# A change to a kernel

A Trainium2 kernel in raw Bass. Each change is traced through the code before it is run; then its result is given, and at the end why.

## The inputs

From the reference program:

~~~python
D_MODEL = 1024
BATCH = 1
SEQ = 256
DEPTH = 4
DEC_BATCH = 8
DEC_SEQ = 4
PAST_LEN = 2048
PAGE_SIZE = 128
N_MIXERS = 3
LAYER_MIXER = tuple(i % N_MIXERS for i in range(DEPTH))
N_GDN = LAYER_MIXER.count(0)
N_MLA = LAYER_MIXER.count(1)
N_MLSTM = LAYER_MIXER.count(2)
GDN_HEADS = D_MODEL // 128
GDN_DK = 128
GDN_DV = 128
GDN_CONV = 4
GDN_CHUNK = 64
GDN_QKV = GDN_HEADS * (2 * GDN_DK + GDN_DV)
GDN_Z = GDN_HEADS * GDN_DV
MLA_HEADS = D_MODEL // 128
MLA_NOPE = 128
MLA_ROPE = 64
MLA_V = 128
MLA_Q_RANK = 3 * D_MODEL // 8
MLA_KV_RANK = D_MODEL // 4
MLA_SCALE = (MLA_NOPE + MLA_ROPE) ** -0.5
ROPE_THETA = 10000.0
Q_BLOCK = 128
ML_HEADS = 4
ML_DK = D_MODEL // (2 * ML_HEADS)
ML_DV = D_MODEL // ML_HEADS
ML_CHUNK = 64
ML_QK = ML_HEADS * ML_DK
ML_V = ML_HEADS * ML_DV
D_FF = ((8 * D_MODEL // 3 + 127) // 128) * 128
EPS = 1e-6
kernel_name = 'hybrid_gdn_mla_mlstm_macaron_step'
~~~

The reference program's inputs, by name, type and shape:

~~~text
x_prompt: float32 [1, 256, 1024]
x_sample: float32 [8, 4, 1024]
state_gdn_S: float32 [2, 8, 8, 128, 128]
state_gdn_conv: float32 [2, 8, 3, 3072]
cache_mla_latent: float32 [1, 160, 128, 256]
cache_mla_rope: float32 [1, 160, 128, 64]
state_mlstm_C: float32 [1, 8, 4, 128, 256]
state_mlstm_n: float32 [1, 8, 4, 128]
state_mlstm_m: float32 [1, 8, 4]
page_table: int32 [8, 16]
norm_gains: float32 [4, 6, 1024]
w_ffn_up: float32 [4, 2, 1024, 5632]
w_ffn_down: float32 [4, 2, 2816, 1024]
gdn_w_in: float32 [2, 1024, 4112]
gdn_conv_w: float32 [2, 4, 3072]
gdn_a_log: float32 [2, 8]
gdn_dt_bias: float32 [2, 8]
gdn_norm_w: float32 [2, 128]
gdn_w_out: float32 [2, 1024, 1024]
mla_w_in: float32 [1, 1024, 704]
mla_q_norm: float32 [1, 384]
mla_kv_norm: float32 [1, 256]
mla_w_uq: float32 [1, 384, 1536]
mla_w_ukv: float32 [1, 256, 2048]
mla_w_out: float32 [1, 1024, 1024]
mlstm_w_in: float32 [1, 1024, 3080]
mlstm_i_bias: float32 [1, 4]
mlstm_f_bias: float32 [1, 4]
mlstm_w_out: float32 [1, 1024, 1024]
~~~

## The kernel

This version passes the check below. Parts that the changes do not touch are left out, as marked.

~~~python
from contextlib import ExitStack
import numpy as np
import concourse.bass as bass
from concourse import mybir
F32 = mybir.dt.float32
F32R = mybir.dt.float32r
I32 = mybir.dt.int32
ALU = mybir.AluOpType
ACT = mybir.ActivationFunctionType
AX = mybir.AxisListType
P = 128
D = 1024
KC = D // P
SEQ = 256
NB, NT = 8, 4
NS = NB * NT
T = SEQ + NS
# ... lines 18 to 23 left out
CH = 64
HG = 8
MH = 8
LH = 4
# ... lines 28 to 35 left out
UNIT = 2048
NRAW = 4
NSPL = 2
def tables():
# ... lines 40 to 57 left out
    add = lambda keep: np.where(keep, 0.0, NEG).astype(np.float32)
    below = lambda l, r, c: (r // (2 << l) == c // (2 << l)) & (r >> l & 1 > 0) & (c >> l & 1 == 0)
    gdn = [("mask", np.concatenate([add(ck <= ci), add(ck < ci)], axis=1)),
           ("smask", np.concatenate([add(same_seq & (st_k <= st_i)), add(same_seq & (st_k < st_i))], axis=1)),
           ("first", (below(0, ci, ck) | (ck == ci)).astype(np.float32)),
# ... lines 63 to 88 left out
    base = [("ident", np.eye(P, dtype=np.float32)), ("turn", np.eye(P, CH, dtype=np.float32)), ("ones", np.ones((P, P), np.float32))]
    return {"c_base": pack(base), "c_gdn": pack(gdn), "c_mla": pack(mla), "c_mlstm": pack(mls)}
SIGNALS = {
# ... lines 92 to 102 left out
    "mla": dict(
# ... lines 104 to 107 left out
        a_csq=3, a_act_seq=2, a_croot=2, a_cq_hi=3, a_q_evac=4, a_v=4, a_ql=1, a_p=8, a_pt=8, a_o_hi=8,
        a_ev_a=40, a_ev_d=40, a_sp=8, a_spt=8, a_own_p=1, a_ce=1, a_wkt=4, a_cqn=3, a_ckv=1, a_cq_split=3, a_dve_seq=35,
        a_kr=1, a_q_cos=4, a_q=4, a_k=4, a_qz=1, a_qr2=1, a_olt=1, a_olf=2, a_s_hi=1,
        a_tok=1, a_pm=8, a_max=8, a_pn=8, a_o_low=8, a_o_split=1, a_own_m=1, a_own_s=1, a_smax=8,
# ... lines 112 to 121 stand in the diff
    ),
}
MIXERS = ("gdn", "mla", "mlstm")
DOWN_K = (6, 6, 5, 5)
# ... lines 126 to 166 left out
def trunk(nc, a, subs):
# ... lines 168 to 182 left out
    def sem(name):
        name = place[here[0]][name][0] if name in place.get(here[0], {}) else name
        if name not in sems:
            sems[name] = ctx.enter_context(nc.semaphore(name))
        return sems[name]
    def before(name):
        return place[here[0]][name][1] if name in place.get(here[0], {}) else 0
    def once(eng, name, v):
        eng.wait_ge(sem(name), v + before(name))
    with ctx:
        raw = [sb(f"raw{s}", [P, UNIT]) for s in range(NRAW)]
        split_at = nc.sbuf_base
        w_hi = [sb(f"w_hi{s}", [P, UNIT], F32R) for s in range(NSPL)]
        w_lo = [sb(f"w_lo{s}", [P, UNIT], F32R) for s in range(NSPL)]
        x = sb("x", [P, KC, T])
        xn_at = nc.sbuf_base
        xn_hi = sb("xn_hi", [P, KC, T], F32R)
        xn_lo = sb("xn_lo", [P, KC, T], F32R)
        base = sb("base", [P, 2 * P + CH])
        ident, swapped, ones = base[:, 0:P], base[:, CH:CH + P], base[:, P + CH:2 * P + CH]
# ... lines 203 to 209 left out
        psum = ctx.enter_context(nc.psum_tensor("psum", [P, 8, 512], F32))
# ... lines 211 to 221 left out
        hi_ready, lo_ready, unit_used = sem("hi_ready"), sem("lo_ready"), sem("unit_used")
# ... lines 223 to 232 left out
        def slot(u, i=0):
            return (u + sum(e + 2 <= u + (0 if isinstance(i, int) else 4) for e in entries)) % NSPL
# ... lines 235 to 243 left out
        def wview(buf, u):
            _, k, n = units[u]
            return buf[:, 0:k * n].rearrange("p (k n) -> p k n", k=k)
# ... lines 247 to 249 left out
        def sp_unit(sp, u):
            if u >= NRAW:
                sp.wait_ge(lo_ready, u - NRAW + 1)
            sp.dma_start(wview(raw[u % NRAW], u), units[u][0]).then_inc(raw_in[u % NRAW], 16)
        def act_split(act, u, i=0):
            if u >= NU:
                return
            act.wait_ge(raw_in[u % NRAW], 16 * i + 16 * (u // NRAW + 1))
            last_use = u - 2 if isinstance(i, int) and u - 2 in entries else u - NSPL + 1
            if last_use > 0:
                act.wait_ge(unit_used, 4 * i + last_use)
            act.activation(wview(w_hi[slot(u, i)], u), wview(raw[u % NRAW], u), ACT.Copy).then_inc(hi_ready, 1)
        def dve_split(dve, u, i=0):
            if u >= NU:
                return
            dve.wait_ge(hi_ready, 4 * i + u + 1)
            dve.tensor_tensor(wview(w_lo[slot(u, i)], u), wview(raw[u % NRAW], u),
                              wview(w_hi[slot(u, i)], u).bitcast(F32), ALU.subtract).then_inc(lo_ready, 1)
        def pe_unit(pe, u, outs, hi, lo, start, stop, i=0, ready=None, late=0, leave=None):
            _, nk, n = units[u]
            pe.wait_ge(lo_ready, 4 * i + u + 1)
            wh, wl = wview(w_hi[slot(u, i)], u), wview(w_lo[slot(u, i)], u)
# ... lines 272 to 285 left out
            last.then_inc(unit_used, 1)
        def second_of(n):
            return ubase[n] + 1 if n < NSUB and subs[n][0] == "ffn" else None
        def act_second(act, n):
            u = second_of(n)
            if u is not None:
                act.wait_ge(raw_in[u % NRAW], 16 * (u // NRAW + 1))
                act.activation(wview(second_hi, u), wview(raw[u % NRAW], u), ACT.Copy).then_inc(second_hi_ready, 1)
# ... lines 294 to 303 left out
        H = KC // 2
        cuts = lambda n: KC if n < NSUB and subs[n][0] == "ffn" else H
        entered = lambda n: sum(cuts(m) for m in range(n))
        half_used = sem("half_used")
        squares_before = lambda q: H * q + q // 2
        def pe_sum_squares(pe, q, i):
# ... lines 310 to 312 left out
            if i == H - 1:
# ... lines 314 to 318 left out
        def pool_sums(pool, q):
            done, chunks = steps_before(q), range(2, H if q % 2 == 0 else H - 1)
            pool.wait_ge(sq_ready, squares_before(q) + (2 if q % 2 else H))
# ... lines 322 to 328 left out
        def pe_filled(pe, u, bank, count):
            pe.wait_ge(hi_ready, u + 1)
            buf = w_hi[slot(u)]
# ... lines 332 to 336 left out
        def pe_leave_part(pe, n):
            pe.wait_ge(y_copied, H * n + 1)
            pe.wait_ge(sq_sum, summed(2 * n + 1))
            pe.matmul(psum[:, 1, 0:T], ones, sq_total, start=True, stop=False)
        def pe_leave_sums(pe, n):
            for k in range(2 * H - 2, 2 * H):
                pe.wait_ge(sq_ready, squares_before(2 * n + 1) + k - H + 2)
# ... lines 344 to 356 left out
        def act_pre(act, n):
            for i in range(H):
# ... lines 359 to 361 left out
            for i in range(H):
                act.wait_ge(f_ready, H * nmix[n] + i + 1)
                act.activation(xn_hi[:, 2 * i:2 * i + 2, :], fbuf[:, i % 2], ACT.Copy).then_inc(xhi_ready, 1)
        def act_pre_ffn(act, n):
# ... lines 366 to 368 left out
            for k in range(KC):
                act.wait_ge(x_ready, entered(n) + k + 1)
                act.activation(xn_hi[:, k, :], x[:, k, :], ACT.Copy, scale=gain(l, g, k)).then_inc(xhi_ready, 1)
# ... lines 372 to 377 left out
        def dve_low_x(dve, n, k):
            l, g = subs[n][1], pre_gain(subs[n])
            dve.wait_ge(xhi_ready, entered(n) + k + 1)
            dve.scalar_tensor_tensor(out=xn_lo[:, k, :], in0=x[:, k, :], scalar=gain(l, g, k),
                                     in1=xn_hi[:, k, :].bitcast(F32), op0=ALU.mult, op1=ALU.subtract).then_inc(xlo_ready, 1)
            if k == 1:
                if n == 0:
                    dve_second(dve, 0)
                dve.tensor_copy(eps_t[:, 3:4], eps_t[:, 0:1]).then_inc(lo_ready, 1)
# ... lines 387 to 393 left out
        def dve_pre(dve, n):
# ... lines 395 to 400 left out
            for i in range(H + 1):
                if i < H:
# ... lines 403 to 408 left out
                if i > 0:
                    dve.wait_ge(xhi_ready, entered(n) + i)
                    dve.tensor_tensor(xn_lo[:, 2 * i - 2:2 * i, :], fbuf[:, (i - 1) % 2],
                                      xn_hi[:, 2 * i - 2:2 * i, :].bitcast(F32), ALU.subtract).then_inc(xlo_ready, 1)
        def xn(part):
            return lambda k: part[:, k, :]
        def x_chunks(pe, n):
            return lambda k: pe.wait_ge(xlo_ready, entered(n) + k // 2 + 1) if k % 2 == 0 else None
        def dve_take_y(dve, n, i):
            l, g = subs[n][1], post_gain(subs[n])
            for k in (2 * i, 2 * i + 1):
                dve.wait_ge(sq_ready, squares_before(2 * n + 1) + i + 1 + (i == H - 1) * (k % 2))
                last = dve.tensor_scalar(y[:, k, :], psum[:, k, 0:T], gain(l, g, k), None, ALU.mult)
            last.then_inc(y_copied, 1)
        def act_square_y(act, n, i, u):
            if i == H - 1:
                act.wait_ge(half_used, n + 1)
                act.activation(sq[:, 2 * i, :], psum[:, 2 * i, 0:T], ACT.Square).then_inc(sq_ready, 1)
                act.wait_ge(unit_used, u + 1)
                act.activation(sq[:, 2 * i + 1, :], psum[:, 2 * i + 1, 0:T], ACT.Square).then_inc(sq_ready, 1)
                return
            act.wait_ge(unit_used, u + 1)
            act.activation(sq[:, 2 * i:2 * i + 2, :], psum[:, 2 * i:2 * i + 2, 0:T], ACT.Square).then_inc(sq_ready, 1)
        def dve_update(dve, n):
            dve.wait_ge(r_ready, 2 * n + 2)
            t = sem("x_term")
            def chunk(i):
                w_ = KC // cuts(n + 1)
                c = slice(w_ * i, w_ * i + w_)
                dve.tensor_tensor(y[:, c, :], y[:, c, :], rr[:, 1:2, :].to_broadcast([P, w_, T]), ALU.mult).then_inc(t, 1)
# ... lines 439 to 446 stand in the diff
        silu_done, h_done, hhi_done, hlo_done = sem("silu_done"), sem("h_done"), sem("hhi_done"), sem("hlo_done")
        gate_ready, pair_read = sem("gate_ready"), sem("pair_read")
        ROUNDS = PAIRS // 2
        DU = len(DOWN_K)
        def sp_ffn(sp, n):
# ... lines 452 to 456 left out
            with sp.Fori(1, ROUNDS) as i:
                for q in range(4):
                    u = u0 + q
                    sp.wait_ge(lo_ready, 4 * i + u - NRAW + 1)
                    sp.dma_start(wview(raw[u % NRAW], u),
# ... lines 462 to 465 left out
        def pe_ffn(pe, n):
            u0, f0 = ubase[n], nffn[n] * PAIRS
            def pair(j, i, jj):
# ... lines 469 to 471 left out
                for g in range(2):
                    pe_unit(pe, u0 + 2 * j + g, [psum[:, s + 2 * g, 0:T], psum[:, s + 2 * g + 1, 0:T]],
                            xn(xn_hi), xn(xn_lo), True, True, i=i, late=2 * n + 1 if jj == 1 and g == 1 else 0)
                    if jj == 1 and g == 0:
                        pe_enter_sums(pe, n)
            pe.wait_ge(lo_ready, u0 + 1)
            pe.wait_ge(second_lo_ready, nffn[n] + 1)
            first_two = ((w_hi[slot(u0)], w_lo[slot(u0)]), (second_hi, second_lo))
            for k in range(KC):
                pe.wait_ge(xhi_ready, entered(n) + k + 1)
                for g, (hi, lo) in enumerate(first_two):
                    wh, wl = wview(hi, u0 + g), wview(lo, u0 + g)
                    for m in range(2):
                        out, c = psum[:, 4 + 2 * g + m, 0:T], slice(m * P, (m + 1) * P)
                        pe.matmul(out, wh[:, k, c], xn_hi[:, k, :], start=k == 0, stop=False)
                        pe.matmul(out, wl[:, k, c], xn_hi[:, k, :], start=False, stop=False)
                pe.wait_ge(xlo_ready, entered(n) + k + 1)
                for g, (hi, lo) in enumerate(first_two):
                    wh = wview(hi, u0 + g)
                    for m in range(2):
                        out, c = psum[:, 4 + 2 * g + m, 0:T], slice(m * P, (m + 1) * P)
                        last = pe.matmul(out, wh[:, k, c], xn_lo[:, k, :], start=False, stop=k == KC - 1)
                    if k == KC - 1:
                        last.then_inc(unit_used, 1)
# ... lines 496 to 500 left out
            for i in range(H):
# ... lines 502 to 504 left out
                for q, nk in enumerate(DOWN_K):
                    if i == 0:
                        pe.wait_ge(hlo_done, f0 + -(-(k0 + nk) // 2))
                    pe_unit(pe, u0 + 2 * PAIRS + DU * i + q, [psum[:, 2 * i, 0:T], psum[:, 2 * i + 1, 0:T]],
                            lambda k: h_hi[:, k0 + k, :], lambda k: h_lo[:, k0 + k, :], q == 0, q == DU - 1,
                            leave=n if i == H - 1 and q == DU - 1 else None)
                    k0 += nk
            pe_leave_sums(pe, n)
        def act_ffn(act, n):
            u0, f0 = ubase[n], nffn[n] * PAIRS
            def pair(j, i, first=False, second=False):
                if not second:
                    act_split(act, u0 + 2 * j + 2, i)
                act_split(act, u0 + 2 * j + 3, i)
                if first:
                    act_root(act, 2 * n)
                    act.preload_act_table_set("silu_and_others")
                    act_split(act, u0 + 4)
# ... lines 523 to 527 left out
            pair(0, 0, first=True)
# ... lines 529 to 533 left out
            act.preload_act_table_set("natural_log_exp_and_others")
            for i in range(H):
                for q in range(DU):
                    if i == H - 1 and q == DU - 1:
                        act_second(act, n + 1)
                    if DU * i + q > 0:
                        act_split(act, u0 + 2 * PAIRS + DU * i + q + 1)
                    if i > 0 and q == 0:
                        act_square_y(act, n, i - 1, u0 + 2 * PAIRS + DU * i - 1)
            act_square_y(act, n, H - 1, uend[n] - 1)
        def dve_ffn(dve, n):
            u0, f0 = ubase[n], nffn[n] * PAIRS
            def pair(j, i, first=False, second=False):
                s = 4 * ((j + 1) % 2)
                if not second:
                    dve_split(dve, u0 + 2 * j + 2, i)
                if first:
                    dve_split(dve, u0 + 2 * j + 3, i)
                dve.wait_ge(unit_used, 4 * i + u0 + 2 * j + 2)
                if first:
# ... lines 554 to 557 left out
                dve_split(dve, u0 + (4 if first else 2 * j + 3), i)
# ... lines 559 to 562 left out
                sl = slice(2 * j, 2 * j + 2) if isinstance(i, int) else bass.ds(4 * i + 2 * j, 2)
                dve.tensor_tensor(h_lo[:, sl, :], fbuf[:, j % 2], h_hi[:, sl, :].bitcast(F32),
                                  ALU.subtract).then_inc(hlo_done, 1)
            pair(0, 0, first=True)
# ... lines 567 to 571 left out
            for i in range(H):
                for q in range(DU):
                    if i == H - 1 and q == DU - 1:
                        dve_second(dve, n + 1)
                    if DU * i + q > 0:
                        dve_split(dve, u0 + 2 * PAIRS + DU * i + q + 1)
                    if i > 0 and q == 0:
                        dve_take_y(dve, n, i - 1)
            dve_take_y(dve, n, H - 1)
        SP, PE, ACTE, DVE, POOL = {"ffn": sp_ffn}, {"ffn": pe_ffn}, {"ffn": act_ffn}, {"ffn": dve_ffn}, {}
        token_tiles = [(slice(0, P), a["x_prompt"][0, 0:P, :], a["y_prompt"][0, 0:P, :]),
                       (slice(P, 2 * P), a["x_prompt"][0, P:2 * P, :], a["y_prompt"][0, P:2 * P, :]),
                       (slice(SEQ, T), a["x_sample"].rearrange("b t d -> (b t) d"),
# ... lines 585 to 667 left out
        def sp_gdn(sp, n):
# ... lines 669 to 684 left out
            sp.wait_ge(unit_used, u0 + 17)
# ... lines 686 to 705 left out
        def pool_gdn(pool, n):
            u0 = ubase[n]
            pool.wait_ge(unit_used, u0 + 17)
# ... lines 709 to 745 left out
        def pe_gdn(pe, n):
            gi, u0 = subs[n][2], ubase[n]
            gates = [psum[0:HG, 4, 0:T], psum[0:HG, 5, 0:T]]
            pe.wait_ge(lo_ready, u0 + 1)
            wh, wl = wview(w_hi[slot(u0)], u0), wview(w_lo[slot(u0)], u0)
            ready = x_chunks(pe, n)
# ... lines 752 to 759 left out
            last.then_inc(unit_used, 1)
# ... lines 761 to 858 left out
        def z_tile(pe, n, t):
# ... lines 860 to 862 left out
            pe.wait_ge(lo_ready, u + 1)
            wh, wl = wview(w_hi[slot(u)], u), wview(w_lo[slot(u)], u)
# ... lines 865 to 871 left out
            else:
                last.then_inc(unit_used, 1)
# ... lines 874 to 913 left out
        def turned(pe, t):
# ... lines 915 to 922 left out
            for hh in range(4):
                if g == 0:
                    last = pe.transpose(psum[:, TBANK[t], hh * P:(hh + 1) * P], q4[:, 1 + v, hh, tile(p)], ident)
                else:
                    for e in range(2):
                        last = pe.matmul(psum[halves(e), TBANK[t], hh * P:(hh + 1) * P], q4[:, 1 + v, 4 + hh, chunk(p, 1 - e)],
                                         ident, start=True, stop=True)
# ... lines 930 to 1101 left out
        def act_gdn(act, n):
            gi, u0 = subs[n][2], ubase[n]
            act_split(act, u0 + 1)
            for i in range(12):
# ... lines 1106 to 1108 left out
                act.wait_ge(unit_used, u0 + i + 2)
# ... lines 1110 to 1125 left out
            def z_copy(t):
                if t % 2 == 0:
                    once(act, "g_zt", t // 2 + 1)
                else:
                    act.wait_ge(unit_used, u0 + 14 + t // 2)
# ... lines 1131 to 1233 left out
            def hi(k):
# ... lines 1235 to 1332 left out
        def dve_gdn(dve, n):
# ... lines 1334 to 1340 left out
            if n > 0:
                dve.wait_ge(unit_used, u0)
            for s in range(2):
                last = dve.memset(cbuf[:, s, :, 0:3], 0.0)
            dve.wait_ge(unit_used, u0 + 1)
# ... lines 1346 to 1409 left out
                dve.tensor_tensor(XT[g][:], B[g][:], gt("first")[:, None, :].to_broadcast([P, 8, CH]), ALU.mult
                                  ).then_inc(sem("g_xt"), 1)
# ... lines 1412 to 1481 left out
            def updated(k):
                g, half, hh = 1 - k // 8, k // 4 % 2, k % 4
                once(dve, "g_ssu", k + 1)
                once(dve, "g_s0d", 4 * (1 - g) + hh + 1)
                v = S0[4 * g + hh][:, 4 * half:4 * half + 4, :]
                dve.tensor_tensor(v, v, psum[:, 0, :].rearrange("q (b e) -> q b e", b=4), ALU.add).then_inc(sem("g_s_new"), 1)
# ... lines 1488 to 1491 left out
            def gated(k):
                p, g = (None, None, 0, 0, 1, 1)[k], k % 2
                once(dve, "g_ot", k + 1)
                src = psum[:, OBANK[k], 0:P] if p is None else psum[:, OBANK[k], :]
                cols = slice(SEQ, T) if p is None else tile(p)
                stt(out=FT[k], in0=four(src), scalar=vec[:, V_GN + gi:V_GN + gi + 1], in1=gz[:, 4 * g:4 * g + 4, cols],
                    op0=ALU.mult, op1=ALU.mult).then_inc(sem("g_f"), 1)
            def low(k):
                p, g = (None, None, 0, 0, 1, 1)[k], k % 2
                once(dve, "g_o_hi", k + 1)
                cols = slice(SEQ, T) if p is None else tile(p)
                dve.tensor_tensor(xn_lo[:, 4 * g:4 * g + 4, cols], FT[k],
                                  xn_hi[:, 4 * g:4 * g + 4, cols].bitcast(F32), ALU.subtract).then_inc(sem("g_o_split"), 1)
            for c in range(4):
                p, e = c // 2, c % 2
                if c > 0:
# ... lines 1508 to 1511 left out
                    updated(4 * c)
# ... lines 1513 to 1521 left out
                if c == 0:
                    updated(0)
                    mean(0, slice(16, 18))
                if e == 1:
                    for g in range(2):
                        once(dve, "g_ay", 2 * p + g + 1)
                        once(dve, "g_qe", 2 * p + g + 1)
                        rows = slice(0, P) if p else halves(1 - g)
                        dve.tensor_tensor(O[rows, g, p], O[rows, g, p], four(psum[rows, AYBANK[g], :]), ALU.add
                                          ).then_inc(sem("g_o"), 1)
                if c == 3:
# ... lines 1533 to 1535 left out
                    mean(2, slice(8, 16))
                updated(4 * c + 2)
                if c == 2:
                    mean(1, slice(0, 8))
# ... lines 1540 to 1543 left out
            gated(0)
            gated(1)
            for k in range(2, 6):
                low(k - 2)
                gated(k)
            low(4)
            low(5)
            once(dve, "g_s_out0", 64)
            for i in range(H):
                if i == H - 1:
                    dve_second(dve, n + 1)
                dve_split(dve, u0 + 17 + i + 1)
# ... lines 1556 to 1584 left out
        if any(q[0] == "mlstm" for q in subs):
            w[0] = 0
            LC = 256
            lkq = carve("l_kq", [P, 2 * LH, T])
            lv, lvs = carve("l_v", [P, 2, LH, LC + 1]), carve("l_vs", [P, LC + 1])
            lo = carve("l_o", [P, 2 * LH, T])
            ltab = carve("l_tab", [P, TAB["c_mlstm"][0].shape[1]])
            Cin = [nc.alloc_sbuf_tensor_at("l_c0", [P, NB, LC + 1], F32, offset=sq_at)]
            Cin += [carve(f"l_c{h}", [P, NB, LC + 1]) for h in range(1, LH)]
            QM, qw = carve("l_qm", [P, LH, NB, NS]), carve("l_qw", [P, LH, NS])
            Vm = carve("l_vm", [P, NB, LC + 1])
            WST, WSs = carve("l_w", [P, LH, 384]), carve("l_ws", [P, NS])
            Hs = carve("l_hs", [P, LC])
            LKD, LKDs = carve("l_kd", [P, 2, LH, P]), carve("l_kds", [P, P])
            Cp = carve("l_cp", [P, LH, LC + 1])
            LCOL = carve("l_col", [P, 155])
            nrow = carve("l_nrow", [NB * LH, P])
            nall, nout = carve("l_nall", [P, LH + NB * LH]), carve("l_nout", [LH + NB * LH, P])
# ... lines 1603 to 1625 left out
        def sp_mlstm(sp, n):
# ... lines 1627 to 1629 left out
            if n > 0:
                once(sp, "unit_used", u0)
            sp.dma_start(ltab[:], a["c_mlstm"]).then_inc(sem("l_tab_in"), 16)
            sp.dma_start(gb[:, 0:1], a["mlstm_i_bias"][g].rearrange("(h o) -> h o", o=1)).then_inc(sem("l_tab_in"), 16)
            sp.dma_start(gb[:, 1:2], a["mlstm_f_bias"][g].rearrange("(h o) -> h o", o=1)).then_inc(sem("l_tab_in"), 16)
            with nc.allow_non_contiguous_dma(reason="32 stabilisers"):
                sp.dma_start(m0[:], a["state_mlstm_m"][g].rearrange("b h -> h b")).then_inc(sem("l_tab_in"), 16)
            sp.dma_start(nrow[:], a["state_mlstm_n"][g].rearrange("b h d -> (b h) d")).then_inc(sem("l_tab_in"), 16)
            for u in range(u0 + NRAW, u0 + 13):
                sp_unit(sp, u)
                h = {5: 1, 6: 2, 7: 3, 8: 0}.get(u - u0)
                if h is not None:
                    sp.dma_start(Cin[h][:, :, 0:LC], a["state_mlstm_C"][g, :, h].rearrange("b d e -> d b e")
# ... lines 1643 to 1649 stand in the diff
                sp.dma_start(a["ml_C_p"][g, 0, h], Cp[:, h, 0:LC]).then_inc(sem("l_c_out1"), 16)
            once(sp, "l_m_new", 1)
            sp.dma_start(a["ml_m_p"][g, 0].rearrange("(h o) -> h o", o=1), mnew[:, 0:1]).then_inc(sem("l_rows_out"), 16)
            with nc.allow_non_contiguous_dma(reason="32 stabilisers"):
                sp.dma_start(a["ml_m_s"][g].rearrange("b h -> h b"), mnew[:, 1:]).then_inc(sem("l_rows_out"), 16)
# ... lines 1655 to 1661 stand in the diff
            once(pool, "l_qw", 1)
            pool.memset(QM[:], 0.0).then_inc(sem("l_zero"), 1)
            once(pool, "l_zero", 1)
            for b in range(NB):
# ... lines 1666 to 1668 left out
            pool.tensor_tensor(Vm[:], lvs[:, None, :].to_broadcast([P, NB, LC + 1]),
                               lt("seq")[:, :, None].to_broadcast([P, NB, LC + 1]), ALU.mult).then_inc(sem("l_vm"), 1)
        def pe_mlstm(pe, n):
            u0 = ubase[n]
            gates = [psum[0:LH, 4, 0:T], psum[0:LH, 5, 0:T]]
            pe.wait_ge(lo_ready, u0 + 1)
            wh, wl = wview(w_hi[slot(u0)], u0), wview(w_lo[slot(u0)], u0)
            ready = x_chunks(pe, n)
            for m in range(2):
                for k in range(KC):
                    if m == 0:
                        ready(k)
                    c = slice(m * LH, (m + 1) * LH)
                    pe.matmul(gates[m], wh[:, k, c], xn_hi[:, k, :], start=k == 0, stop=False)
                    pe.matmul(gates[m], wh[:, k, c], xn_lo[:, k, :], start=False, stop=False)
                    last = pe.matmul(gates[m], wl[:, k, c], xn_hi[:, k, :], start=False, stop=k == KC - 1)
            last.then_inc(unit_used, 1)
            once(pe, "l_tab_in", 80)
            pe.transpose(psum[:, 6, 0:NB * LH], nrow[:], ident[0:NB * LH, 0:NB * LH]).then_inc(sem("l_n_turned"), 1)
            for i in range(8):
                if i >= 2:
                    once(pe, "l_evac", i - 1)
# ... lines 1691 to 1693 left out
                if i < 4:
                    pe_unit(pe, u, [psum[:, b, 0:T], psum[:, b + 1, 0:T]], xn(xn_hi), xn(xn_lo), True, True)
                else:
                    pe.wait_ge(lo_ready, u + 1)
                    wh, wl = wview(w_hi[slot(u)], u), wview(w_lo[slot(u)], u)
                    for t, (cols, _, _) in enumerate(token_tiles):
                        out = psum[0:cols.stop - cols.start, b + t // 2, (t % 2) * LC:(t % 2 + 1) * LC]
                        for k in range(KC):
                            pe.matmul(out, xn_hi[:, k, cols], wh[:, k, :], start=k == 0, stop=False)
                            pe.matmul(out, xn_hi[:, k, cols], wl[:, k, :], start=False, stop=False)
                            last = pe.matmul(out, xn_lo[:, k, cols], wh[:, k, :], start=False, stop=k == KC - 1)
                    last.then_inc(unit_used, 1)
                if i == 3:
                    ml_columns(pe)
            o_tile(pe, n, 0, ())
# ... lines 1709 to 1713 left out
            o_tile(pe, n, 1, ())
# ... lines 1715 to 1719 left out
            o_tile(pe, n, 2, range(0, 5))
            ml_num(pe, 0)
            o_tile(pe, n, 3, range(5, 10))
            ml_keys_turned(pe, 0)
            ml_keys_turned(pe, 1)
            o_tile(pe, n, 4, range(10, 15))
            ml_num(pe, 1)
# ... lines 1727 to 1744 stand in the diff
                c = 9 * r
                for p in range(2):
                    pe.transpose(psum[:, 7, c + 4 * p:c + 4 * p + 4], rows4(row)[:, tile(p)], ident[0:LH, 0:LH])
                for h in range(LH):
# ... lines 1749 to 1754 left out
        def o_tile(pe, n, t, ups):
            u = ubase[n] + 9 + t // 2
            once(pe, "l_evac", 7 if t < 2 else 7 + t)
            if t < 2:
                once(pe, "l_vs", 3)
            pe.wait_ge(lo_ready, u + 1)
            wh, wl = wview(w_hi[slot(u)], u), wview(w_lo[slot(u)], u)
            out, c, ups = psum[:, t % 2, 0:T], tile(t % 2), list(ups)
            for k in range(KC):
                pe.matmul(out, wh[:, k, c], xn_hi[:, k, :], start=k == 0, stop=False)
                pe.matmul(out, wh[:, k, c], xn_lo[:, k, :], start=False, stop=False)
# ... lines 1766 to 1772 stand in the diff
        def ml_samples(pe):
            once(pe, "l_n0", 1)
            once(pe, "l_tabr", 1)
            bank = psum[:, 6, :]
            pe.matmul(bank[:, 0:NS], identL[:], smaskL[:], start=True, stop=False)
# ... lines 1778 to 1782 left out
            for h in range(LH):
                last = pe.matmul(bank[quarter(h), 2 * NS:2 * NS + P], smp(lkq[:, h, :]), ident, start=True, stop=True)
            last.then_inc(sem("l_sk"), 1)
        def ml_decays(pe, h):
            if h < 2:
                once(pe, "l_evac", 8)
# ... lines 1789 to 1802 left out
        def ml_sample_num(pe):
# ... lines 1804 to 1806 left out
            for h in range(LH):
                pe.matmul(psum[quarter(h), 7, 0:LC + 1], WSs[quarter(h), :], lvs[quarter(h), :], start=True, stop=False)
# ... lines 1809 to 1811 left out
            for b in range(NB):
                for h in range(LH):
                    last = pe.matmul(psum[quarter(h), 7, 0:LC + 1], QM[:, h, b, :], Cin[h][:, b, :], start=False,
                                     stop=b == NB - 1)
            last.then_inc(sem("l_ns"), 1)
        def ml_update(pe, q):
# ... lines 1818 to 1821 left out
            elif q == 1:
                once(pe, "l_hs", 1)
            else:
                once(pe, "l_c_new", q - 1)
            pe.matmul(psum[:, 6 + q % 2, 0:LC + 1], LKDs[quarter(h), :], Vm[quarter(h), b, :], start=True, stop=True
                      ).then_inc(sem("l_u"), 1)
        def ml_num(pe, it):
# ... lines 1829 to 1835 left out
            for h in range(LH):
                out = psum[:, NBANK[it][h], 0:LC + 1]
# ... lines 1838 to 1841 left out
        def ml_keys_turned(pe, p):
            once(pe, "l_hn", p + 1)
            for h in range(LH):
                last = pe.transpose(psum[:, 2 + p, h * P:(h + 1) * P], lkq[:, h, tile(p)], ident)
            last.then_inc(sem("l_kt"), 1)
        def ml_state(pe, h):
            once(pe, "l_hn", 4 + h + 1)
            for p in range(2):
                last = pe.matmul(psum[:, CBANK[h], 0:LC + 1], LKD[:, p, h, :], lv[:, p, h, :], start=p == 0, stop=p == 1)
            last.then_inc(sem("l_cp"), 1)
        def ml_turned(pe, k):
            it, g = ((0, 0), (1, 0), (0, 1), (1, 1), (None, None))[k]
            if k < 4:
                once(pe, "l_cpe", (1, 3, 2, 4)[k])
                for q in range(4):
# ... lines 1857 to 1872 stand in the diff
                    act.activation(lkq[:, LH + 2 * i:LH + 2 * i + 2, :], psum[:, b:b + 2, 0:T], ACT.Copy,
                                   scale=P ** -0.5).then_inc(sem("l_evac"), 1)
                elif i < 4:
                    act.activation(lkq[:, 2 * i - 4:2 * i - 2, :], psum[:, b:b + 2, 0:T], ACT.Copy).then_inc(sem("l_evac"), 1)
                else:
                    act.activation(lv[:, :, i - 4, 0:LC], psum[:, b, :].rearrange("p (t e) -> p t e", t=2), ACT.Copy
                                   ).then_inc(sem("l_evac"), 1)
                if i == 1:
                    once(act, "l_abs", 1)
                    act.activation(tmp4(1), tmp4(1), ACT.Exp, scale=-1.0).then_inc(seq, 1)
# ... lines 1883 to 1888 stand in the diff
                    once(act, "l_colc", 1)
                    act.activation(LCOL[:, WJCOL:27], LCOL[:, WJCOL:27], ACT.Exp).then_inc(sem("l_colx"), 1)
            def o_copy(t):
                if t % 2 == 0:
                    once(act, "l_zt", t // 2 + 1)
                else:
                    act.wait_ge(unit_used, u0 + 10 + t // 2)
                act.activation(lo[:, t, :], psum[:, t % 2, 0:T], ACT.Copy).then_inc(sem("l_evac"), 1)
            def o_sigmoid(j):
                v = lo[:, 2 * j:2 * j + 2, :]
                once(act, "l_evac", 8 + 2 * j + 2)
                act.activation(v, v, ACT.Sigmoid).then_inc(sem("l_sg"), 1)
# ... lines 1901 to 1906 left out
            def normed(it):
                once(act, "l_r", it + 1)
                for h in range(LH):
                    act.activation(Hn[:, it, h, :], psum[:, NBANK[it][h], 0:LC], ACT.Copy, scale=RD[:, it, h:h + 1]
                                   ).then_inc(sem("l_hn"), 1)
            act_split(act, u0 + 10)
            o_copy(0)
# ... lines 1914 to 1917 left out
            o_copy(1)
            weights(2)
            weights(3)
            act_split(act, u0 + 11)
            act.preload_act_table_set("sigmoid_and_others")
            o_sigmoid(0)
            once(act, "l_r_s", 1)
            act.activation(Hs[:], psum[:, 7, 0:LC], ACT.Copy, scale=RS[:, 2:3]).then_inc(sem("l_hs"), 1)
            o_copy(2)
            normed(0)
            o_copy(3)
            act_split(act, u0 + 12)
            o_sigmoid(1)
            o_copy(4)
            normed(1)
            o_copy(5)
            act_split(act, u0 + 13)
            for h in range(LH):
                once(act, "l_cp", h + 1)
# ... lines 1937 to 1959 stand in the diff
            def step(ins):
                cnt[0] += 1
                ins.then_inc(seq, 1)
                dve.wait_ge(seq, before("l_dve_seq") + cnt[0])
            dve_split(dve, u0 + 1)
            if n > 0:
                dve.wait_ge(unit_used, u0)
            dve.memset(lv[:, :, :, LC:LC + 1], 1.0)
            dve.memset(lvs[:, LC:LC + 1], 1.0).then_inc(sem("l_ones"), 1)
            once(dve, "xlo_ready", entered(n + 1))
            dve.wait_ge(unit_used, u0 + 1)
            once(dve, "l_tab_in", 80)
            dve.tensor_copy(identL[:], ident)
# ... lines 1973 to 1976 left out
            dve.scalar_tensor_tensor(out=tmp4(1), in0=tmp4(0), scalar=-1.0, in1=tmp4(0), op0=ALU.mult,
                                     op1=ALU.max).then_inc(sem("l_abs"), 1)
            once(dve, "l_n_turned", 1)
            for h in range(LH):
# ... lines 1981 to 1987 stand in the diff
                                                  op1=ALU.subtract))
                    step(dve.tensor_tensor_scan(rows4(LB), lt("keep")[0:LH], tmp4(3), 0.0, ALU.mult, ALU.add))
# ... lines 1990 to 1995 stand in the diff
                    step(dve.tensor_tensor(rows4(LMT), rows4(LB), rows4(LM), ALU.add))
                    dve.tensor_scalar(rows4(LNT), rows4(LMT), -1.0, None, ALU.mult)
                    dve.tensor_copy(mnew[:, 0:1], rows4(LMT)[:, SEQ - 1:SEQ])
# ... lines 1999 to 2005 left out
                elif i == 4:
# ... lines 2007 to 2009 left out
                    once(dve, "l_evac", 2)
                    dve.tensor_tensor(qw[:], smp(lkq[:, LH:2 * LH, :]), WB(), ALU.mult).then_inc(sem("l_qw"), 1)
                if i >= 4:
                    dve.wait_ge(unit_used, u0 + i + 2)
                    dve.tensor_copy(lvs[quarter(i - 4), 0:LC], psum[0:NS, 2 * (i % 2) + 1, 0:LC]).then_inc(sem("l_vs"), 1)
            def updated(qs):
                for q in qs:
                    h, b = q // NB, q % NB
                    c = 27 + NS * h + NT * b + NT - 1
                    once(dve, "l_u", q + 1)
                    dve.scalar_tensor_tensor(out=Cin[h][:, b, :], in0=Cin[h][:, b, :], scalar=LCOL[:, c:c + 1],
                                             in1=psum[:, 6 + q % 2, 0:LC + 1], op0=ALU.mult, op1=ALU.add
                                             ).then_inc(sem("l_c_new"), 1)
# ... lines 2023 to 2030 left out
            def denominators(it):
                once(dve, "l_num", it + 1)
                b0, b1 = NBANK[it][0], NBANK[it][2]
                dve.tensor_copy(DN[:, it, 0:2, None], psum[:, b0:b0 + 2, LC:LC + 1])
                step(dve.tensor_copy(DN[:, it, 2:4, None], psum[:, b1:b1 + 2, LC:LC + 1]))
# ... lines 2036 to 2041 left out
            dve_split(dve, u0 + 10)
# ... lines 2043 to 2050 left out
            step(dve.tensor_copy(RS[:, 0:1], psum[:, 7, LC:LC + 1]))
            inverse_of(RS[:, 0:1], LCOL[:, EMCOL + 8:EMCOL + 9], RS[:, 2:3], "l_r_s")
            dve_split(dve, u0 + 11)
            updated(range(0, 5))
            denominators(0)
            updated(range(5, 10))
            keys(0)
            keys(1)
            dve_split(dve, u0 + 12)
            updated(range(10, 15))
# ... lines 2061 to 2074 stand in the diff
                once(dve, "l_ot", (1, 2, 5, 3, 4, 5)[k])
                once(dve, "l_sg", 2 + 2 * g)
                gate = lo[:, 4 * g:4 * g + 4, :]
                if it is None:
                    ins = dve.tensor_tensor(by_head(LFS[g]), smallT[:, 2 * g:2 * g + 2], by_head(smp(gate)), ALU.mult)
                else:
                    ins = dve.tensor_tensor(LFT[2 * it + g], psum[:, LOBANK[k], :].rearrange("p (h i) -> p h i", h=4),
                                            gate[:, :, tile(it)], ALU.mult)
                ins.then_inc(sem("l_f"), 1)
            def low(k):
                it, g = l_item(k)
                once(dve, "l_o_hi", k + 1)
# ... lines 2087 to 2099 stand in the diff
                dve_split(dve, u0 + 13 + i + 1)
                dve_take_y(dve, n, i)
        SP["mlstm"], PE["mlstm"], ACTE["mlstm"], DVE["mlstm"], POOL["mlstm"] = sp_mlstm, pe_mlstm, act_mlstm, dve_mlstm, pool_mlstm
        if any(q[0] == "mla" for q in subs):
# ... lines 2104 to 2148 left out
            page_bufs += [[split_pages[slot(ub + 7 + i)], split_pages[NSPL + slot(ub + 7 + i)]] for i in range(2)]
# ... lines 2150 to 2159 left out
        def sp_mla(sp, n):
# ... lines 2161 to 2163 left out
            if n > 0:
                once(sp, "unit_used", u0)
# ... lines 2166 to 2171 left out
            for b in range(NB):
                if b < 2:
                    sp.wait_ge(lo_ready, u0 + 5 + 2 * b)
                elif b < LSLOTS:
                    sp.wait_ge(unit_used, u0 + 4 + b)
# ... lines 2177 to 2216 left out
        def pe_mla(pe, n):
            u0 = ubase[n]
            ready = x_chunks(pe, n)
            for i in range(2):
                pe_unit(pe, u0 + i, [psum[:, 2 * i, 0:T], psum[:, 2 * i + 1, 0:T]], xn(xn_hi), xn(xn_lo),
                        True, True, ready=ready if i == 0 else None)
            u = u0 + 2
            pe.wait_ge(lo_ready, u + 1)
            wh, wl = wview(w_hi[slot(u)], u), wview(w_lo[slot(u)], u)
            for out, c in ((psum[:, 7, 0:T], slice(0, P)), (psum[0:ROPE, 6, 0:T], slice(P, P + ROPE))):
                for k in range(KC):
                    pe.matmul(out, wh[:, k, c], xn_hi[:, k, :], start=k == 0, stop=False)
                    pe.matmul(out, wh[:, k, c], xn_lo[:, k, :], start=False, stop=False)
                    last = pe.matmul(out, wl[:, k, c], xn_hi[:, k, :], start=False, stop=k == KC - 1)
# ... lines 2231 to 2235 left out
            last.then_inc(unit_used, 1)
# ... lines 2237 to 2247 left out
            for i in range(4):
# ... lines 2249 to 2254 left out
                pe.wait_ge(lo_ready, u + 1)
                wh, wl = wview(w_hi[slot(u)], u), wview(w_lo[slot(u)], u)
# ... lines 2257 to 2269 left out
                last.then_inc(unit_used, 1)
# ... lines 2271 to 2454 left out
        def act_mla(act, n):
# ... lines 2456 to 2464 left out
            for i in range(2):
                act_split(act, u0 + i + 1)
                act.wait_ge(unit_used, u0 + i + 1)
# ... lines 2468 to 2475 left out
            act.wait_ge(unit_used, u0 + 3)
# ... lines 2477 to 2488 left out
            for i in range(4):
                act.wait_ge(unit_used, u0 + 3 + i + 1)
# ... lines 2491 to 2521 left out
            for b in range(NB):
# ... lines 2523 to 2537 left out
                act.activation(xn_hi[:, b, 0:SEQ], psum[:, 3, 0:SEQ], ACT.Copy).then_inc(sem("a_o_hi"), 1)
# ... lines 2539 to 2559 left out
        def dve_mla(dve, n):
# ... lines 2561 to 2627 left out
            def low(h):
                once(dve, "a_o_hi", h + 1)
                dve.tensor_tensor(xn_lo[:, h, 0:SEQ], psum[:, 3, 0:SEQ], xn_hi[:, h, 0:SEQ].bitcast(F32), ALU.subtract
                                  ).then_inc(sem("a_o_low"), 1)
# ... lines 2632 to 2684 left out
            dve.tensor_tensor(xn_lo[:, :, SEQ:T], psum[:, 7, 0:2 * P].rearrange("p (h q) -> p h q", h=MH),
                              xn_hi[:, :, SEQ:T].bitcast(F32), ALU.subtract).then_inc(sem("a_o_split"), 1)
# ... lines 2687 to 2720 left out
        def _(pe):
# ... lines 2722 to 2734 left out
            for n, sub in enumerate(subs):
# ... lines 2736 to 2741 left out
                if n + 1 < NSUB:
                    pe.wait_ge(y_copied, H * n + 2)
# ... lines 2744 to 2823 left out
~~~

## The check

Each version is built for the chip and then run in the instruction-level simulator with its race detector on. The run must end, and the outputs must be finite and agree with the reference within bounds. A version can fail by a data race, a semaphore race, a deadlock, NaN or inf, wrong values, a read of memory that it has not written, or a refusal by the build. The simulator fills memory that was never written with NaN and refuses most reads of bytes that still belong to an earlier tile.

## Change 1, to the kernel above

~~~diff
--- before.py
+++ after.py
@@ -112,10 +112,10 @@
         a_sol=8, a_cd=1, a_c=1, a_cb=2, a_po=1, a_so=1,
     ),
     "mlstm": dict(
-        l_tab_in=80, l_c_in0=16, l_c_in1=16, l_c_in2=16, l_c_in3=16, l_c_out0=64, l_c_out1=64, l_rows_out=64,
+        l_tab_in=80, l_c_in0=16, l_c_in1=16, l_c_in2=16, l_c_in3=16, l_c_out0=48, l_c_out1=64, l_rows_out=64,
         l_n_turned=2, l_col=1, l_sk=1, l_d=4, l_kk=4, l_ns=1, l_num=2, l_kt=2, l_cp=4, l_u=32, l_ot=5, l_zt=4,
         l_evac=16, l_act_seq=1, l_lnp=1, l_lwi=1, l_colx=1, l_ws=1, l_w=4, l_hs=1, l_hn=8, l_cpe=4, l_sg=4,
-        l_o_hi=6, l_n_out=1,
+        l_o_hi=6, l_n_out=1, l_c0_saved=16,
         l_dve_seq=17, l_tabr=1, l_ones=1, l_abs=1, l_m_new=1, l_pre_rows=1, l_n0=1, l_vs=4, l_colc=1, l_qw=1, l_st_s=1,
         l_kd_s=1, l_st=4, l_kd=2, l_r_s=1, l_r=2, l_c_new=32, l_nall=1, l_f=6, l_o_split=6,
         l_zero=1, l_qm=1, l_vm=1,
@@ -439,8 +439,10 @@
                 dve.wait_ge(t, entered(n + 1) - entered(1) + i + 1)
                 dve.tensor_tensor(x[:, c, :], x[:, c, :], y[:, c, :], ALU.add).then_inc(x_ready, 1)
             dve_enter(dve, n + 1, chunk)
-        def pe_out(pe, n, u0, hi, lo, ready):
-            for i in range(H):
+        def pe_out(pe, n, u0, hi, lo, ready, first=0):
+            for i in range(first, H):
+                if first and i == H - 1:
+                    once(pe, "l_n_out", 1)
                 pe_unit(pe, u0 + i, [psum[:, 2 * i, 0:T], psum[:, 2 * i + 1, 0:T]], hi, lo, True, True,
                         ready=ready if i == 0 else None, leave=n if i == H - 1 else None)
             pe_leave_sums(pe, n)
@@ -1643,7 +1645,8 @@
                                  ).then_inc(sem(f"l_c_in{h}"), 16)
             for h in range(LH):
                 once(sp, "l_c_new", 8 * h + 8)
-                sp.dma_start(a["ml_C_s"][g, :, h].rearrange("b d e -> d b e"), Cin[h][:, :, 0:LC]).then_inc(sem("l_c_out0"), 16)
+                sp.dma_start(a["ml_C_s"][g, :, h].rearrange("b d e -> d b e"), Cin[h][:, :, 0:LC]
+                             ).then_inc(sem(("l_c0_saved", "l_c_out0")[h > 0]), 16)
                 sp_unit(sp, u0 + 13 + h)
             once(sp, "l_cpe", LH)
             for h in range(LH):
@@ -1655,7 +1658,8 @@
             once(sp, "l_n_out", 1)
             sp.dma_start(a["ml_n_p"][g, 0], nout[0:LH, :]).then_inc(sem("l_rows_out"), 16)
             sp.dma_start(a["ml_n_s"][g].rearrange("b h d -> (b h) d"), nout[LH:, :]).then_inc(sem("l_rows_out"), 16)
-            once(sp, "l_c_out0", 64)
+            once(sp, "l_c0_saved", 16)
+            once(sp, "l_c_out0", 48)
             once(sp, "l_c_out1", 64)
             once(sp, "l_rows_out", 64)
         def pool_mlstm(pool, n):
@@ -1727,18 +1731,29 @@
             o_tile(pe, n, 5, range(15, 20))
             for h in range(LH):
                 ml_state(pe, h)
-            o_tile(pe, n, 6, range(20, 25))
-            ml_turned(pe, 0)
-            ml_turned(pe, 1)
-            o_tile(pe, n, 7, range(25, 32))
-            ml_turned(pe, 2)
-            ml_turned(pe, 3)
-            ml_turned(pe, 4)
+            o_tile(pe, n, 6, range(20, 26))
+            for k in range(5):
+                ml_turned(pe, k)
+            o_tile(pe, n, 7, range(26, 32))
+            once(pe, "l_o_split", 3)
+            once(pe, "l_evac", 15)
+            pe.wait_ge(lo_ready, u0 + 14)
+            wh, wl = wview(w_hi[slot(u0 + 13)], u0 + 13), wview(w_lo[slot(u0 + 13)], u0 + 13)
+            for g in range(2):
+                if g == 1:
+                    once(pe, "l_o_split", 6)
+                for m in range(2):
+                    if g == 0 and m == 1:
+                        once(pe, "l_evac", 16)
+                    out, c = psum[:, m, 0:T], slice(m * P, (m + 1) * P)
+                    for k in range(4 * g, 4 * g + 4):
+                        pe.matmul(out, wh[:, k, c], xn_hi[:, k, :], start=k == 0, stop=False)
+                        pe.matmul(out, wh[:, k, c], xn_lo[:, k, :], start=False, stop=False)
+                        last = pe.matmul(out, wl[:, k, c], xn_hi[:, k, :], start=False, stop=k == KC - 1)
+            last.then_inc(unit_used, 1)
             once(pe, "l_nall", 1)
-            once(pe, "l_evac", 16)
-            pe.transpose(psum[0:LH + NB * LH, 1, 0:P], nall[:], ident).then_inc(sem("l_n_turned"), 1)
-            once(pe, "l_n_out", 1)
-            pe_out(pe, n, u0 + 13, xn(xn_hi), xn(xn_lo), lambda k: once(pe, "l_o_split", 3 + 3 * (k // 4)) if k % 4 == 0 else None)
+            pe.transpose(psum[0:LH + NB * LH, 7, 0:P], nall[:], ident).then_inc(sem("l_n_turned"), 1)
+            pe_out(pe, n, u0 + 13, xn(xn_hi), xn(xn_lo), None, first=1)
         def ml_columns(pe):
             once(pe, "l_pre_rows", 1)
             for r, row in enumerate((LA, LWJ, LNT)):
@@ -1766,7 +1781,7 @@
                 last = pe.matmul(out, wl[:, k, c], xn_hi[:, k, :], start=False, stop=k == KC - 1)
                 if k == KC - 1:
                     last.then_inc(unit_used if t % 2 else sem("l_zt"), 1)
-                if k in (0, 2, 3, 5, 7) and ups:
+                if k in ((0, 2, 3, 5, 7), (0, 1, 2, 4, 5, 6))[t > 5] and ups:
                     ml_update(pe, ups.pop(0))
             for q in ups:
                 ml_update(pe, q)
@@ -1857,16 +1872,17 @@
                     h, e = 2 * g + q // 2, q % 2
                     last = pe.transpose(psum[:, LOBANK[3 * g + it], q * P:(q + 1) * P], Hn[:, it, h, tile(e)], ident)
             else:
-                once(pe, "l_c_new", NB * LH)
+                once(pe, "l_hs", 1)
                 for e in range(2):
-                    last = pe.transpose(psum[:, 6, tile(e)], Hs[:, tile(e)], ident)
+                    last = pe.transpose(psum[:, 6, SEQ + e * P:SEQ + e * P + P], Hs[:, tile(e)], ident)
             last.then_inc(sem("l_ot"), 1)
         def act_mlstm(act, n):
             u0 = ubase[n]
             seq = sem("l_act_seq")
             act_split(act, u0 + 1)
             for i in range(8):
-                act_split(act, u0 + i + 2)
+                if i != 3:
+                    act_split(act, u0 + i + 2)
                 act.wait_ge(unit_used, u0 + i + 2)
                 b = 2 * (i % 2)
                 if i < 2:
@@ -1883,6 +1899,7 @@
                     act.wait_ge(seq, before("l_act_seq") + 1)
                     act.activation(tmp4(2), tmp4(1), ACT.Ln, bias=ones[0:LH, 0:1]).then_inc(sem("l_lnp"), 1)
                 elif i == 2:
+                    act_split(act, u0 + 5)
                     once(act, "l_pre_rows", 1)
                     act.activation(smp(rows4(LWI)), smp(rows4(LWI)), ACT.Exp).then_inc(sem("l_lwi"), 1)
                 elif i == 5:
@@ -1937,23 +1954,29 @@
                 act.activation(Cp[:, h, :], psum[:, CBANK[h], 0:LC + 1], ACT.Copy).then_inc(sem("l_cpe"), 1)
             o_sigmoid(2)
             o_copy(6)
-            o_copy(7)
-            o_sigmoid(3)
-            act.preload_act_table_set("natural_log_exp_and_others")
-            for k in range(6):
+            def high(k):
                 it, g = l_item(k)
                 once(act, "l_f", k + 1)
                 src, cols = (LFS[g], slice(SEQ, T)) if it is None else (LFT[2 * it + g], tile(it))
                 act.activation(xn_hi[:, 4 * g:4 * g + 4, cols], src, ACT.Copy).then_inc(sem("l_o_hi"), 1)
-                if k == 2:
-                    once(act, "l_n_turned", 2)
-                    act.activation(nout[:], psum[0:LH + NB * LH, 1, 0:P], ACT.Copy).then_inc(sem("l_n_out"), 1)
-            once(act, "l_c_out0", 64)
+            act.wait_ge(unit_used, u0 + 13)
+            for k in range(3):
+                high(k)
+            o_copy(7)
+            o_sigmoid(3)
+            for k in range(3, 6):
+                high(k)
+            once(act, "l_c0_saved", 16)
             for i in range(H):
                 if i == H - 1:
                     act_second(act, n + 1)
                 act_split(act, u0 + 13 + i + 1)
+                if i == 0:
+                    act.preload_act_table_set("natural_log_exp_and_others")
                 act_square_y(act, n, i, u0 + 13 + i)
+                if i == 0:
+                    once(act, "l_n_turned", 2)
+                    act.activation(nout[:], psum[0:LH + NB * LH, 7, 0:P], ACT.Copy).then_inc(sem("l_n_out"), 1)
         def dve_mlstm(dve, n):
             u0 = ubase[n]
             seq, cnt = sem("l_dve_seq"), [0]
@@ -1981,7 +2004,8 @@
                 last = dve.tensor_copy(Cin[h][:, :, LC], psum[:, 6, 0:NB * LH].rearrange("p (b h) -> p b h", b=NB)[:, :, h])
             last.then_inc(sem("l_n0"), 1)
             for i in range(8):
-                dve_split(dve, u0 + i + 2)
+                if i != 2:
+                    dve_split(dve, u0 + i + 2)
                 if i == 1:
                     once(dve, "l_lnp", 1)
                     step(dve.scalar_tensor_tensor(out=tmp4(3), in0=tmp4(0), scalar=0.0, in1=tmp4(2), op0=ALU.min,
@@ -1990,6 +2014,7 @@
                     step(dve.tensor_tensor(rows4(LA), rows4(LI), rows4(LB), ALU.subtract))
                     step(dve.tensor_copy(tmp4(3), rows4(LA)))
                     dve.tensor_scalar(tmp4(3)[:, 0:1], tmp4(3)[:, 0:1], 0.0, None, ALU.max)
+                    dve_split(dve, u0 + 4)
                     step(dve.tensor_tensor(sq3(tmp4(3))[:, :, 0], sq3(tmp4(3))[:, :, 0], m0[:], ALU.max))
                     step(dve.tensor_tensor_scan(rows4(LM), lt("drop")[0:LH], tmp4(3), 0.0, ALU.add, ALU.max))
                     dve.tensor_scalar(rows4(LNM), rows4(LM), -1.0, None, ALU.mult)
@@ -2061,14 +2086,7 @@
             denominators(1)
             updated(range(15, 20))
             dve_split(dve, u0 + 13)
-            updated(range(20, 32))
-            once(dve, "l_cpe", LH)
-            once(dve, "l_c_new", 32)
-            dve.tensor_copy(nall[:, 0:LH, None], Cp[:, :, LC:LC + 1])
-            for h in range(LH):
-                last = dve.tensor_copy(nall[:, LH:].rearrange("p (b h) -> p b h", b=NB)[:, :, h], Cin[h][:, :, LC])
-            last.then_inc(sem("l_nall"), 1)
-            smallT = psum[:, 6, 0:2 * P].rearrange("p (e h t) -> p h e t", e=2, h=LH)
+            smallT = psum[:, 6, SEQ:SEQ + 2 * P].rearrange("p (e h t) -> p h e t", e=2, h=LH)
             by_head = lambda v: v.rearrange("p (h e) t -> p h e t", e=2)
             def gated(k):
                 it, g = l_item(k)
@@ -2087,13 +2105,23 @@
                 src, cols = (LFS[g], slice(SEQ, T)) if it is None else (LFT[2 * it + g], tile(it))
                 dve.tensor_tensor(xn_lo[:, 4 * g:4 * g + 4, cols], src, xn_hi[:, 4 * g:4 * g + 4, cols].bitcast(F32),
                                   ALU.subtract).then_inc(sem("l_o_split"), 1)
-            gated(0)
-            gated(1)
-            for k in range(2, 6):
-                low(k - 2)
+            updated(range(20, 26))
+            for k in range(3):
+                updated(range(26 + k, 27 + k))
                 gated(k)
-            low(4)
-            low(5)
+            updated(range(29, 32))
+            for k in range(3):
+                low(k)
+            for k in range(3, 6):
+                gated(k)
+            for k in range(3, 6):
+                low(k)
+            once(dve, "l_cpe", LH)
+            once(dve, "l_c_new", 32)
+            dve.tensor_copy(nall[:, 0:LH, None], Cp[:, :, LC:LC + 1])
+            for h in range(LH):
+                last = dve.tensor_copy(nall[:, LH:].rearrange("p (b h) -> p b h", b=NB)[:, :, h], Cin[h][:, :, LC])
+            last.then_inc(sem("l_nall"), 1)
             for i in range(H):
                 if i == H - 1:
                     dve_second(dve, n + 1)
~~~

### Trace

1. Hunks in order.
 - `SIGNALS`: `l_c_out0` 64→48, new `l_c0_saved=16`.
 - `pe_out`: a `first` argument, and a wait on `l_n_out` before i=3 (banks 6, 7).
 - `sp_mlstm`: head 0's state store now counts on `l_c0_saved`, with the final waits split to match.
 - `pe_mlstm`: o_tile 6 carries updates 20..25; all five `ml_turned` calls move ahead of o_tile 7, which carries 26..31; unit u0+13 is inlined over banks 0 and 1; the `nall` transpose moves to bank 7.
 - `o_tile`: six update points for t>5.
 - `ml_turned(4)`: waits on `l_hs` instead of `l_c_new` 32, and writes bank 6 from column SEQ.
 - `act_mlstm`: split u0+5 moved; `high(k)` split around o_copy(7); the `nout` copy moved.
 - `dve_mlstm`: split u0+4 moved; updates interleaved with `gated`; `nall` moved late; `smallT` moved to column SEQ.

2. Counts. Head 0 posts 16 to `l_c0_saved`; heads 1..3 post 48 to `l_c_out0`. ACT waits `l_c0_saved` 16 before act_square_y, because `l_c0` lies at `sq_at`. SP issues that store after `l_c_new` 8. Heads 1 to 3 are no longer awaited by ACT before that point, but SP still waits for all 48 at its end. Totals agree with the table.

3. Could the moved splits deadlock? ACT at i=2 issues split u0+4, waits `unit_used` u0+4, evacuates, then issues split u0+5, whose own wait is `unit_used` u0+5−2+1 = u0+4, already met. DVE's split u0+4 now sits in the i==1 code and needs `hi_ready` u0+5, which ACT gives at the start of i=2, after `unit_used` u0+3. PE reaches u0+3 with `lo_ready` u0+3, which DVE posted at the top of its i=1. No cycle, and the order of units on each engine stays ascending.

4. Does `high(0)` overwrite `xn_hi` while o_tile 7 still reads it? The mLSTM units count the gates as 1, eight tiles as 8 and four odd o_tiles as 4, so `act.wait_ge(unit_used, u0 + 13)` is met only when o_tile 7 is done. The `low` writes of `xn_lo` follow `l_o_hi`. Closed there.

5. Banks 0 and 1 for the inlined unit. o_copy(6) is the 15th `l_evac` and reads bank 0; o_copy(7) is the 16th and reads bank 1. PE waits 15 before m=0 and 16 before m=1. For g=1, `start=k == 0` is false, so k=4..7 accumulate on k=0..3, with nothing else starting a group in those banks between. `once(pe, "l_o_split", 3)` and 6 cover the two head halves. ACT's o_copy(7) needs only `unit_used` and `l_f` 3, and DVE's gated(0..2) need `l_ot` 1, 2, 5 and `l_sg` 2, all issued earlier. No cycle here.

6. ml_turned(4) and the updates in bank 6. With SEQ=256 and P=128 the transposes write `psum[:, 6, SEQ + e * P:SEQ + e * P + P]`, that is columns 256..383 and 384..511. The bank ends at 512, so this is in bounds. The updates write `psum[:, 6 + q % 2, 0:LC + 1]` with LC=256, so columns 0..256. Column 256 belongs to both. Even q goes to bank 6: 20, 22, 24, then 26, 28, 30.

7. Is the transpose ordered after DVE's read of update 24? DVE reads `in1=psum[:, 6 + q % 2, 0:LC + 1]` for q=24 and then makes `l_c_new` 25. PE's last update before the transposes is q=25, whose wait is `once(pe, "l_c_new", q - 1)` = 24, which covers reads 0..23 only. Between it and ml_turned(4) PE waits on `l_cpe` (1, 3, 2, 4), posted by ACT after `l_cp`, and then on `l_hs` 1, posted by ACT long before. None of these follows DVE's read 24. The removed `once(pe, "l_c_new", NB * LH)` was the wait that ordered it. So the PE write of column 256 of bank 6 and DVE's read of the same column are unordered. They also touch one bank × quadrant from two engines, which the Trainium skill's PSUM page says raises a collision even at disjoint columns.

8. The other direction: does the transposed data survive until it is read? PE issues ml_update(26) in o_tile 7 after ml_turned(4), with `start=True` over columns 0..256. That replaces column 256, which `smallT` views as e=0, h=0, t=0. gated(2) (the sample item, `l_ot` 5) reads `smallT` after updated(28), so it finds an update's last column in place of the transposed `Hs` column. This happens on every schedule.

9. gated(2) against ml_update(30). DVE's loop trip k=2 does updated(28), making `l_c_new` 29, then gated(2), reading bank 6 columns 256..511. ml_update(30) waits exactly for `l_c_new` 29 and then writes bank 6 columns 0..256. Nothing makes it wait for gated(2). A second unordered pair, overlapping at column 256 and conflicting on the bank.

10. The late `nout` path. The `nall` transpose to bank 7 follows `l_nall`, after `l_c_new` 32, so every read of bank 7 by the updates is past. `pe_out` waits `l_n_out` before i=3 writes banks 6 and 7. ACT makes `l_n_out` after act_square_y(0), which needs `unit_used` u0+14, already posted by the inlined unit. It closes without a cycle. gated(5) reads `smallT` before `l_o_split` 6, hence before those bank 6 writes.

11. Weighing. No deadlock was found, and shapes and operands look legal. The one-column overlap gives wrong values for one sample token on every schedule, but the missing order on bank 6 (DVE's read of update 24 against ml_turned(4), then gated(2) against ml_update(30)) is met earlier, and the race detector is on. The forecast is a data race on PSUM bank 6, with wrong values behind it.

Verdict before the run: it fails with a data race (chance of passing: 4 in 100).

### Result

The version failed with a data race.

~~~text
PsumBankConflict: PSUM bank conflict (core 0): PE WRITE(psum) and the earlier DVE READ(psum) both use PSUM bank 6, partitions 0-31, and nothing orders them: the earlier instruction is DVE instruction #1176 and engine PE is only synchronized with DVE instructions through #1175.
Prior Instruction I-24563 : DVE TensorScalarPtr wait:S[mix9]>=28 out=[dt.float32@l_c3_117_set:[[2056, 128], [1, 257]]] in=[dt.float32@l_c3_117_set:[[2056, 128], [1, 257]], dt.float32@l_col_127_set+126:[[155, 128], [1, 1]], dt.float32@psum_set+3072:[[4096, 128], [1, 257]]] op0=AluOpType.mult reverse0=False op1=AluOpType.add reverse1=False apply_transpose=False is_tensor_scalar_addr=False is_scalar_tensor_tensor=True is_tensor_tensor_scan=False negate_second_output=False  update:S[mix42]++1
Current Instruction I-13502 :  PE Matmult wait:S[mix19]>=6 out=[dt.float32@psum_set+3328:[[4096, 128], [1, 128]]] in=[dt.float32@base_set:[[320, 128], [1, 128]], dt.float32@l_hs_123_set:[[256, 128], [1, 128]]] start_tensor_calc=True stop_tensor_calc=True is_transpose=True tile_size=(128, 128) tile_position=(0, 0) 
~~~

## Trying a fix

Step 7 found this: offsets 3072 and 3328 are update 24's read and `ml_turned(4)`'s write. Steps 8 and 9 are met by putting the transposes after `l_c_new` 32, with gated(2) following. Likewise ACT's square overwrites `l_c0` (at `sq_at`) without awaiting the late `nall` copy; `l_nall` orders it.

~~~diff
--- before.py
+++ after.py
@@ -1733,7 +1733,8 @@
                 ml_state(pe, h)
             o_tile(pe, n, 6, range(20, 26))
-            for k in range(5):
+            for k in range(4):
                 ml_turned(pe, k)
             o_tile(pe, n, 7, range(26, 32))
+            ml_turned(pe, 4)
             once(pe, "l_o_split", 3)
             once(pe, "l_evac", 15)
@@ -1873,5 +1874,5 @@
                     last = pe.transpose(psum[:, LOBANK[3 * g + it], q * P:(q + 1) * P], Hn[:, it, h, tile(e)], ident)
             else:
-                once(pe, "l_hs", 1)
+                once(pe, "l_c_new", NB * LH)
                 for e in range(2):
                     last = pe.transpose(psum[:, 6, SEQ + e * P:SEQ + e * P + P], Hs[:, tile(e)], ident)
@@ -1973,4 +1974,5 @@
                 act_split(act, u0 + 13 + i + 1)
                 if i == 0:
+                    once(act, "l_nall", 1)
                     act.preload_act_table_set("natural_log_exp_and_others")
                 act_square_y(act, n, i, u0 + 13 + i)
@@ -2108,7 +2110,6 @@
             updated(range(20, 26))
             for k in range(3):
-                updated(range(26 + k, 27 + k))
+                updated(range(26 + 2 * k, 28 + 2 * k))
                 gated(k)
-            updated(range(29, 32))
             for k in range(3):
                 low(k)
~~~

All 32 updates are read before the transposes, and gated(2) follows update 31 on DVE, so waiting for `l_c_new` 32 closes no cycle. gated(5) finishes before `l_o_split` 6, long before bank 6 is written again. `l_nall` needs nothing from ACT's final loop. Signal totals stay unchanged. The remaining risk is buffer aliasing in left-out lines, above all `LFT` storage and the stores of heads 1 to 3. A pass is likely. Chance of passing: 80 in 100.

The patched version passed the check.

The pass confirms the patched order on bank 6: `ml_turned(pe, 4)` comes after `l_c_new` 32, and gated(2) after update 31. It was not run on a chip. The patch cures the fault but gives up the sample transposes ahead of o_tile 7, and DVE now takes two updates before each of gated(0) to gated(2). The `l_nall` wait follows from the code; no run tested it alone.

## Why change 1 failed

The rule that decides is on the Trainium skill's PSUM page: two engines on one bank × quadrant must be ordered, even at disjoint columns. The old `once(pe, "l_c_new", NB * LH)` supplied that order. For `l_c0`, the copy into `nall` used to precede gated(0), and so ACT's squares; once it is moved late, the squares need a wait that covers it. A chip is harmed too: update 26 also overwrites transposed column 256.

The trace in hindsight. The forecast was right, by the pair that step 7 named. Step 1 says that all five `ml_turned` calls move ahead of o_tile 7; the first two stood there already, and only the last three move. Step 3 has one slip, in where a count is posted: the count `unit_used` u0+3 ends unit u0+2, which does need `lo_ready` u0+3 (`pe_unit` waits `u + 1`), but DVE posts that by its split of u0+2 at the top of i=0; the top of i=1 posts u0+4. Its conclusion stands.

Steps 8 and 9, the overwritten column and `gated(2)` against update 30, are not reached in the failing run; both conclusions hold, though `gated(2)` reads only columns 256..319 and 384..447 of the range that step 9 gives, and neither fault is in the patched version, since no update follows the transposes. Step 8's sample item for k=2 leans on the left-out `l_item`, though `l_ot` value 5 at k=2 supports it.

Steps 2 and 10 note that `l_c0` lies at `sq_at` and that the `nall` work comes late, but do not join the two: act_square_y(0) could overwrite column LC of `l_c0` before DVE copies it. The failing run stopped before it could show this.

To carry over. When a wait is dropped because a PSUM output moves to other columns of the same bank, check that some remaining wait covers the last access, read or write, to that bank × quadrant by each other engine, and count the columns inclusively: here 257 columns from 0 reach column 256. When a read is moved later, check also that whatever reuses its bytes still waits for it.
